# Startup of the first block: how the conditioning columns (adaLN shift and scale) are computed and on which engines

A Trainium2 kernel in Tile, reviewed for correctness before it was run.

## The reference

~~~python
import jax, jax.numpy as jnp
from jax import lax
import numpy as np
D_MODEL = 1024
BATCH = 1
SEQ = 2048
DEPTH = 1
CHUNK = 64
EPS = 1e-6
HEAD_DV = 64
MIX_W = D_MODEL
RET_W = MIX_W // 4
GLA_W = MIX_W // 4
HG_W = MIX_W - RET_W - GLA_W
RET_HEADS = RET_W // HEAD_DV
HG_HEADS = HG_W // HEAD_DV
GLA_HEADS = GLA_W // HEAD_DV
RET_DK = 64
HG_DK = 64
GLA_DK = HEAD_DV // 2
RET_KW = RET_HEADS * RET_DK
HG_FD = HG_HEADS * HG_DK
GLA_KW = GLA_HEADS * GLA_DK
GLA_RANK = 16
GLA_GATE_NORM = 16.0
ROPE_BASE = 10000.0
D_FF = 256 * ((8 * D_MODEL // 3 + 255) // 256)
CONV_W = 3
IN_SIZES = (RET_KW, RET_KW, RET_W, RET_W,
            HG_FD, HG_FD, HG_W, HG_W,
            GLA_KW, GLA_KW, GLA_W, GLA_W, GLA_RANK)
N_IN = sum(IN_SIZES)
kernel_name = "hybrid_ret_hgrn2_gla_convffn_adaln"
def rms_norm(x):
    xf = x.astype(jnp.float32)
    return (xf * lax.rsqrt(jnp.mean(xf * xf, axis=-1, keepdims=True) + EPS)).astype(x.dtype)
def split_heads(t, h):
    b, s, _ = t.shape
    return t.reshape(b, s, h, -1).transpose(0, 2, 1, 3)
def merge_heads(t):
    b, h, s, d = t.shape
    return t.transpose(0, 2, 1, 3).reshape(b, s, h * d)
def rotary(t, pos):
    d = t.shape[-1]
    inv = ROPE_BASE ** (-jnp.arange(0, d, 2, dtype=jnp.float32) / d)
    ang = pos.astype(jnp.float32)[:, None] * inv[None, :]
    cos, sin = jnp.cos(ang).astype(t.dtype), jnp.sin(ang).astype(t.dtype)
    t1, t2 = t[..., : d // 2], t[..., d // 2:]
    return jnp.concatenate([t1 * cos - t2 * sin, t1 * sin + t2 * cos], axis=-1)
def retention_chunkwise(q, k, v, log_gamma):
    out_dtype = v.dtype
    q, k, v = (a.astype(jnp.float32) for a in (q, k, v))
    b, h, t, dk = q.shape
    dv = v.shape[-1]
    n = t // CHUNK
    qc = q.reshape(b, h, n, CHUNK, dk)
    kc = k.reshape(b, h, n, CHUNK, dk)
    vc = v.reshape(b, h, n, CHUNK, dv)
    idx = jnp.arange(CHUNK, dtype=jnp.float32)
    lg = log_gamma[:, None]
    rel = idx[:, None] - idx[None, :]
    decay = jnp.where(rel >= 0, jnp.exp(lg[..., None] * jnp.maximum(rel, 0.0)), 0.0)
    scores = jnp.einsum('bhnid,bhnjd->bhnij', qc, kc) * decay[None, :, None]
    o_intra = jnp.einsum('bhnij,bhnje->bhnie', scores, vc)
    k_dec = jnp.exp(lg * (CHUNK - 1 - idx))
    u = jnp.einsum('bhnjd,bhnje->bhnde', kc * k_dec[None, :, None, :, None], vc)
    chunk_decay = jnp.exp(log_gamma * CHUNK)[None, :, None, None]
    def step(s, u_n):
        return chunk_decay * s + u_n, s
    _, s_prev = lax.scan(step, jnp.zeros((b, h, dk, dv), jnp.float32), jnp.moveaxis(u, 2, 0))
    s_prev = jnp.moveaxis(s_prev, 0, 2)
    q_dec = jnp.exp(lg * (idx + 1.0))
    o_inter = jnp.einsum('bhnid,bhnde->bhnie', qc * q_dec[None, :, None, :, None], s_prev)
    return (o_intra + o_inter).reshape(b, h, t, dv).astype(out_dtype)
def gated_state_chunkwise(q, k, v, log_f):
    out_dtype = v.dtype
    q, k, v, log_f = (a.astype(jnp.float32) for a in (q, k, v, log_f))
    b, h, t, dk = q.shape
    dv = v.shape[-1]
    n = t // CHUNK
    def to_chunks(a):
        return jnp.moveaxis(a.reshape(b, h, n, CHUNK, a.shape[-1]), 2, 0)
    causal = jnp.tril(jnp.ones((CHUNK, CHUNK), dtype=bool))[:, :, None]
    def step(s, inp):
        qn, kn, vn, gn = inp
        cum = jnp.cumsum(gn, axis=2)
        rel = jnp.where(causal, cum[:, :, :, None, :] - cum[:, :, None, :, :], -jnp.inf)
        attn = jnp.einsum('bhid,bhjd,bhijd->bhij', qn, kn, jnp.exp(rel))
        o = jnp.einsum('bhij,bhje->bhie', attn, vn) + jnp.einsum('bhid,bhde->bhie', qn * jnp.exp(cum), s)
        last = cum[:, :, -1:, :]
        s_new = jnp.exp(last[:, :, 0, :])[..., None] * s + jnp.einsum('bhjd,bhje->bhde', kn * jnp.exp(last - cum), vn)
        return s_new, o
    _, o = lax.scan(step, jnp.zeros((b, h, dk, dv), jnp.float32),
                    (to_chunks(q), to_chunks(k), to_chunks(v), to_chunks(log_f)))
    return jnp.moveaxis(o, 0, 2).reshape(b, h, t, dv).astype(out_dtype)
def token_mixer(h, w_in, w_gla_up, b_gla, lb, head_gain, w_out, pos):
    proj = h @ w_in
    offs = np.cumsum(np.array(IN_SIZES))[:-1].tolist()
    (rq, rk, rv, rg, hq, hf, hi, hg, aq, ak, av, ag, alow) = jnp.split(proj, offs, axis=-1)
    log_gamma = jnp.log1p(-(2.0 ** (-5.0 - jnp.arange(RET_HEADS, dtype=jnp.float32))))
    q_r = rotary(split_heads(rq, RET_HEADS), pos)
    k_r = rotary(split_heads(rk, RET_HEADS), pos) * (RET_DK ** -0.5)
    o_r = retention_chunkwise(q_r, k_r, split_heads(rv, RET_HEADS), log_gamma)
    o_r = merge_heads(rms_norm(o_r)) * jax.nn.silu(rg)
    z = split_heads(hf, HG_HEADS).astype(jnp.float32)
    lbh = lb.reshape(HG_HEADS, HG_DK)[None, :, None, :]
    log_f = jnp.logaddexp(jnp.log1p(-lbh) + jax.nn.log_sigmoid(z), jnp.log(lbh))
    key_h = (1.0 - lbh) * jax.nn.sigmoid(-z)
    o_h = gated_state_chunkwise(jax.nn.silu(split_heads(hq, HG_HEADS)), key_h,
                                split_heads(hi, HG_HEADS), log_f)
    o_h = merge_heads(rms_norm(o_h)) * jax.nn.silu(hg)
    g_log = jax.nn.log_sigmoid((alow @ w_gla_up + b_gla).astype(jnp.float32)) / GLA_GATE_NORM
    o_a = gated_state_chunkwise(split_heads(aq, GLA_HEADS),
                                split_heads(ak, GLA_HEADS) * (GLA_DK ** -0.5),
                                split_heads(av, GLA_HEADS), split_heads(g_log, GLA_HEADS))
    o_a = merge_heads(rms_norm(o_a)) * jax.nn.silu(ag)
    o = jnp.concatenate([o_r, o_h.astype(o_r.dtype), o_a.astype(o_r.dtype)], axis=-1) * head_gain
    return o @ w_out
def conv_ffn(h, w_up, conv_w, conv_b, w_down):
    u = h @ w_up
    u = lax.conv_general_dilated(u, conv_w.reshape(CONV_W, 1, 2 * D_FF), window_strides=(1,),
                                 padding=[(CONV_W - 1, 0)], dimension_numbers=('NWC', 'WIO', 'NWC'),
                                 feature_group_count=2 * D_FF) + conv_b
    val, gate = jnp.split(u, 2, axis=-1)
    return (jax.nn.silu(gate) * val) @ w_down
def setup_inputs(seed: int = 0) -> dict:
    key = jax.random.key(seed)
    ks = jax.random.split(key, 15)
    f32 = jnp.float32
    def nrm(k, shape, s):
        return jax.random.normal(k, shape, f32) * s
    return {
        "x": nrm(ks[0], (BATCH, SEQ, D_MODEL), 1.0),
        "c": nrm(ks[1], (BATCH, D_MODEL), 1.0),
        "w_in": nrm(ks[2], (DEPTH, D_MODEL, N_IN), D_MODEL ** -0.5),
        "w_gla_up": nrm(ks[3], (DEPTH, GLA_RANK, GLA_KW), GLA_RANK ** -0.5),
        "b_gla": nrm(ks[4], (DEPTH, GLA_KW), 0.01),
        "lb_logits": nrm(ks[5], (DEPTH, HG_FD), 0.5),
        "head_gain": 1.0 + nrm(ks[6], (DEPTH, MIX_W), 0.02),
        "w_out": nrm(ks[7], (DEPTH, MIX_W, D_MODEL), MIX_W ** -0.5),
        "w_ada": nrm(ks[8], (DEPTH, D_MODEL, 6 * D_MODEL), 0.5 * D_MODEL ** -0.5),
        "b_ada": nrm(ks[9], (DEPTH, 6 * D_MODEL), 0.01),
        "w_up": nrm(ks[10], (DEPTH, D_MODEL, 2 * D_FF), D_MODEL ** -0.5),
        "conv_w": nrm(ks[11], (DEPTH, CONV_W, 2 * D_FF), CONV_W ** -0.5),
        "conv_b": nrm(ks[12], (DEPTH, 2 * D_FF), 0.01),
        "w_down": nrm(ks[13], (DEPTH, D_FF, D_MODEL), D_FF ** -0.5),
        "final_gain": 1.0 + nrm(ks[14], (D_MODEL,), 0.02),
    }
def reference(x, c, w_in, w_gla_up, b_gla, lb_logits, head_gain, w_out, w_ada, b_ada,
              w_up, conv_w, conv_b, w_down, final_gain):
    pos = jnp.arange(x.shape[1], dtype=jnp.int32)
    lb_all = jnp.cumsum(jax.nn.softmax(lb_logits.astype(jnp.float32), axis=0), axis=0)
    lb_all = lb_all - lb_all[0:1]
    c_act = jax.nn.silu(c)
    for l in range(DEPTH):
        mod = (c_act @ w_ada[l] + b_ada[l])[:, None, :]
        sh1, sc1, g1, sh2, sc2, g2 = jnp.split(mod, 6, axis=-1)
        h = rms_norm(x) * (1.0 + sc1) + sh1
        x = x + g1 * token_mixer(h, w_in[l], w_gla_up[l], b_gla[l], lb_all[l], head_gain[l], w_out[l], pos)
        h = rms_norm(x) * (1.0 + sc2) + sh2
        x = x + g2 * conv_ffn(h, w_up[l], conv_w[l], conv_b[l], w_down[l])
    return rms_norm(x) * final_gain
_drawn_inputs = setup_inputs
def setup_inputs(seed=0):
    import zlib
    import numpy as np
    out = dict(_drawn_inputs(seed))
    spreads = {}
    factors = {'b_gla': 25.135,
     'head_gain': 71.122,
     'b_ada': 4.607,
     'conv_b': 106.994,
     'final_gain': 22.307}
    for name, (base, spread) in spreads.items():
        noise = np.random.default_rng([zlib.crc32(name.encode()), seed]).standard_normal(out[name].shape)
        drawn = base * np.exp(spread * noise) if base else spread * noise
        out[name] = __import__('jax').numpy.asarray(drawn.astype(out[name].dtype))
    for name, factor in factors.items():
        out[name] = (out[name] * factor).astype(out[name].dtype)
    return out
~~~

## The kernel before

This version passed the check below.

Parts that the change does not touch are left out, as marked.

~~~python
import heapq
import math
from contextlib import ExitStack
import concourse.bass as bass
import concourse.tile as tile
from concourse import mybir
from concourse._compat import with_exitstack
F32 = mybir.dt.float32
F32R = mybir.dt.float32r
I32 = mybir.dt.int32
U32 = mybir.dt.uint32
AF = mybir.ActivationFunctionType
ALU = mybir.AluOpType
PSUM = bass.MemoryType.PSUM
P = 128
D = 1024
SEQ = 2048
KD = D // P
TB = 512
NB = SEQ // TB
NCH = TB // P
NCHUNK = SEQ // P
NTE, NTL = 6, 2
DFF = 2816
NF = DFF // P
EPS = 1e-6
FCH = [2] * 11
NSB = 2
SB = 2 * TB
ORDER = [("h", 0), ("g", 0), ("h", 1), ("h", 2), ("h", 3), ("r", 0), ("r", 1)]
KTILES = [t for kind, u in ORDER for t in {"h": [2 + u], "g": [6, 7], "r": [u]}[kind]]
V_BADA, V_BGLA, V_LB, V_HG, V_CW, V_CB, V_FG, NV = 0, 48, 49, 53, 61, 193, 237, 245
C_ID, C_CAUS, C_QD, C_KD, C_GC, C_ONE, C_SELH, C_SELG, NC_ = 0, 128, 256, 260, 264, 266, 267, 269, 273
MAGIC = float(0x5F3759DF)
NA4 = 8
NRAW = 2
HOT = 600
CHAIN = 400
AFTER = 200
M512, M272, M256, MF, ML, MT, MO, MS = 0.227, 0.127, 0.12, 0.224, 0.5, 0.44, 1.6, 0.85
LEVEL_GAP = (3.2, 4.2)
POST_GAP = 21.0
LAND = 7.5
FIRST_GAP = 8.0
PAIR_GAP = (5.2, 6.4)
RIDE = (2.4, 7.4, 2), (3.8, 9.0, 2)
STAT_GAP, STAT_LAND, NORM_GAP = 2.4, 3.0, 2.0
class Clock:
# ... lines 49 to 58 left out
    def ride(self, fn, soon, late, n=0):
        ticket = [fn]
        def go():
            if ticket and self.free(n):
                ticket.pop()()
            elif ticket:
                self.riders.append(go)
        def alone():
            if ticket and self.free(n):
                ticket.pop()()
            elif ticket:
                self.at(0.4, alone)
# ... lines 71 to 101 left out
    def _start(self):
        if not self.busy and self.line:
            self.busy = True
            t, step = self.line.pop(0)
            self.at(max(0.0, t - self.t), step)
@with_exitstack
def trunk(ctx, tc, xT, vecs, cvec, cst, rope, msk, wada, win, walow, wgla, wout, wup, wdown, out):
    nc = tc.nc
    pc = ctx.enter_context(tc.tile_pool(name="const", bufs=1))
    pdr = ctx.enter_context(tc.tile_pool(name="scratch", bufs=1, space=bass.MemoryType.DRAM))
    sb = lambda n, b: ctx.enter_context(tc.tile_pool(name=n, bufs=b))
# ... lines 113 to 118 left out
    pu = mix.enter_context(tc.tile_pool(name="unit", bufs=2))
    p1 = mix.enter_context(tc.tile_pool(name="const1", bufs=1))
    pp = ctx.enter_context(tc.tile_pool(name="ps", bufs=1, space=PSUM))
    clock = Clock()
    adv = clock.adv
    def acc_ps(name):
        return pp.tile([P, 512], F32, tag="acc", name=name, bufs=4)
    def lev_ps(name):
        return pp.tile([P, 512], F32, tag="lev", name=name, bufs=2)
# ... lines 128 to 131 left out
    def late_ps(name, hold=2.0):
        clock.take(hold)
        return pp.tile([P, 512], F32, tag="late", name=name, bufs=2)
    def tmp(name, shape=(P, 512)):
        return pt.tile(list(shape), F32, tag="te", name=name, bufs=NTE)
    def late(name):
        return pt.tile([P, 512], F32, tag="tl", name=name, bufs=NTL)
    def small(name, n=8):
        return pc.tile([P, n], F32, tag="sm", name=name, bufs=8)
    V, S, G, T = nc.vector, nc.scalar, nc.gpsimd, nc.tensor
    x0 = [px.tile([P, SB], F32, tag="xy", name=f"x0_{k}", bufs=4) for k in range(KD // 2)]
    for k, t in enumerate(x0):
        S.dma_start(t[:].rearrange("p (a n) -> p a n", a=2), xT[0, :, 2 * k:2 * k + 2, :])
    vec = pc.tile([P, 117], F32, tag="vec", name="vec")
    nc.sync.dma_start(vec[:], vecs[:, 0:117])
    c_all = pc.tile([P, NC_], F32, tag="cst", name="c_all")
    m_all = p1.tile([P, 112], U32, tag="msk", name="m_all")
# ... lines 149 to 154 left out
    def newton(x, y, n):
        V.tensor_scalar(y[:].bitcast(I32), x[:].bitcast(I32), -0.5, MAGIC, op0=ALU.mult, op1=ALU.add)
        a = small("nw", n)
        for _ in range(3):
            V.scalar_tensor_tensor(a[:], y[:], -0.5, y[:], op0=ALU.mult, op1=ALU.mult)
            V.tensor_tensor(a[:], a[:], x[:], op=ALU.mult)
            V.scalar_tensor_tensor(y[:], a[:], 1.5, y[:], op0=ALU.add, op1=ALU.mult)
    oml = p1.tile([P, 4], F32, tag="oml", name="oml")
    lb = p1.tile([P, 4], F32, tag="lb", name="lb")
    lg = vec[:, V_LB:V_LB + 4]
    e = small("lbe", 4)
    V.tensor_tensor(e[:], lg, lg, op=ALU.subtract)
    S.activation(e[:], e[:], AF.Exp)
    r = small("lbr", 4)
    V.reciprocal(r[:], e[:])
    V.tensor_tensor(e[:], e[:], r[:], op=ALU.mult)
    V.tensor_tensor(lb[:], e[:], e[:], op=ALU.subtract)
    V.tensor_scalar(oml[:], lb[:], -1.0, 1.0, op0=ALU.mult, op1=ALU.add)
    c_act = pa.tile([P, D], F32, tag="a4k", name="c_act")
    c_row = pt.tile([KD, P], F32, tag="te", name="c_row", bufs=NTE)
    nc.sync.dma_start(c_row[:], cvec.rearrange("o (k p) -> (o k) p", p=P))
    mod = pc.tile([P, 48], F32, tag="mod", name="mod")
    bada1 = vec[:, V_BADA:V_BADA + 48]
    for g in (1, 4):
        V.tensor_scalar(bada1[:, 8 * g:8 * g + 8], bada1[:, 8 * g:8 * g + 8], 1.0, None, op0=ALU.add)
    def ada_load(m, early):
        if early:
            raw = pa.tile([P, D], F32, tag="a4k", name=f"wada{m}")
        else:
            raw = pw.tile([P, D], F32, tag="wraw", name=f"wada{m}", bufs=NRAW)
        nc.sync.dma_start(raw[:], wada[m])
        return raw
    def ada(m, raw=None):
        if raw is None:
            raw = ada_load(m, False)
        V.tensor_tensor_reduce(raw[:], raw[:], c_act[:], 1.0, bada1[:, m:m + 1], op0=ALU.mult, op1=ALU.add,
                               accum_out=mod[:, m:m + 1])
        if m == 47:
            held[0] -= 1
    held = [1]
    def room(n):
        while held[0] + n > NA4:
            yield 1.0
        held[0] += n
    SH1, SC1, G1, SH2, SC2, G2 = (mod[:, i * 8:i * 8 + 8] for i in range(6))
    kept = {}
    def keep(key, t):
        kept[key] = pdr.tile([P, t.shape[-1]], F32, tag=f"kept{key}", name=f"kept{key}")
# ... lines 203 to 210 left out
    def ada_next():
        if loaded:
            pinned(lambda: ada(*loaded.pop()))
        m = later.pop(0) if later else None
        if m is not None:
            raw = p1.tile([P, D], F32, tag="wada", name=f"wada{m}", bufs=1)
            nc.sync.dma_start(raw[:], wada[m])
            loaded.append((m, raw))
    def piece(src, name, key, both=False, ahead=50, tags=(("whi", 3), ("wlo", 3)), parts=None, n=1024):
        ada_next()
        with tc.high_priority(offset=ahead):
            hi, lo = (pw.tile([P, 1024], F32R, tag=t, name=n + name, bufs=bufs) for n, (t, bufs) in zip("hl", tags))
# ... lines 223 to 226 left out
            raw = pw.tile([P, 1024], F32, tag="wraw", name="r" + name, bufs=NRAW)
            if parts:
                for dst, part in parts(raw):
                    nc.sync.dma_start(dst, part)
            else:
                nc.sync.dma_start(raw[:], src)
# ... lines 233 to 246 left out
    HALVES = [slice(0, TB // 2), slice(TB // 2, TB)]
    ready = {}
    def cf_gemm(name, i, parts=(slice(0, TB),)):
        if name in ready:
            return ready.pop(name)
        hi, lo = piece(win[i], name, f"i{i}")
        ps = acc_ps("ps" + name)
# ... lines 254 to 259 left out
    def tf_gemm(name, i):
        if name in ready:
            return ready.pop(name)
        pss = [acc_ps(f"ps{name}_{j}") for j in range(NCH // 2)]
        for half in range(2):
# ... lines 265 to 277 left out
        pss = [acc_ps(f"ps{name}_{c}") for c in range(NCH)]
        for n, ks in enumerate((range(0, 3), range(3, 6), range(6, 8))):
            def parts(raw):
                t = raw[:, 0:272 * len(ks)].rearrange("p (k n) -> p k n", n=272)
                for half in range(2):
                    own = [k for k in ks if k // 4 == half]
                    if own:
                        a, m = own[0], len(own)
                        yield t[:, a - ks[0]:a - ks[0] + m, 0:256], \
                            win[i + half][:, (a % 4) * 256:(a % 4 + m) * 256].rearrange("p (k n) -> p k n", n=256)
                yield t[:, :, 256:272], walow[:, ks[0]:ks[-1] + 1, :]
            hi, lo = piece(None, f"{name}_{n}", f"v{n}", parts=parts, n=272 * len(ks))
            for c in range(NCH):
                cs = slice(c * P, (c + 1) * P)
                for k in ks:
                    sl = slice((k - ks[0]) * 272, (k - ks[0] + 1) * 272)
                    split3(pss[c][:, 0:272], (h[k][:, 0, cs], h[k][:, 1, cs]), (hi[:, sl], lo[:, sl]), k == 0, k == KD - 1)
                adv(3 * len(ks) * M272)
        return pss
    def tf512(name, i):
        pss = [acc_ps(f"ps{name}_{c}") for c in range(NCH)]
        for q4 in range(4):
            half, sub = q4 // 2, q4 % 2
            src = win[i + half:i + half + 3:2][:, :, sub * 512:(sub + 1) * 512].rearrange("a p n -> p a n")
            ada_next()
            with tc.high_priority(offset=50):
                raw = pw.tile([P, 2, 512], F32, tag="wraw", name=f"r{name}_{q4}", bufs=NRAW)
                nc.sync.dma_start(raw[:], src)
                hi = pw.tile([P, 2, 512], F32R, tag="whi", name=f"h{name}_{q4}")
                lo = pw.tile([P, 2, 512], F32R, tag="wlo", name=f"l{name}_{q4}")
                S.copy(hi[:], raw[:])
                key = f"t{i}_{q4}l"
                flat = lo[:].rearrange("p a n -> p (a n)")
                if key in kept:
                    nc.sync.dma_start(flat.bitcast(F32), kept[key][:])
                else:
                    marked(V.tensor_tensor(lo[:], raw[:], hi[:], op=ALU.subtract))
                    keep(key, flat)
            for c in range(NCH):
                cs = slice(c * P, (c + 1) * P)
                for kk in range(2):
                    k = half * 4 + sub * 2 + kk
                    sl = slice(kk * 256, (kk + 1) * 256)
                    split3(pss[c][:].rearrange("p (a n) -> p a n", a=2), (h[k][:, 0, cs], h[k][:, 1, cs]),
                           (hi[:, :, sl], lo[:, :, sl]), k == 0, k == KD - 1)
                    adv(3 * M512)
        return pss
    def rstd(acc, name, bc, then, bank=None, gap=4.5):
        bank = bank or late_ps
        def first():
            p = bank("ss" + name)
            for c in range(NCH):
                tiled(p[:, c:c + 1], acc[:, c * P:(c + 1) * P], ones)
            x, r = small("ms" + name, NCH), small("rs" + name, NCH)
            with tc.high_priority(offset=CHAIN):
                V.tensor_scalar(x[:], p[:, 0:NCH], 1.0 / D, EPS, op0=ALU.mult, op1=ALU.add)
                newton(x, r, NCH)
            clock.at(gap, lambda: second(r))
        def second(r):
            p = bank("bc" + name)
            for c in range(NCH):
                T.matmul(p[:, c * P:(c + 1) * P], r[:, c:c + 1].to_broadcast([P, P]), ident, start=True, stop=True)
            S.copy(bc, p[:])
            then()
        return first
    def sumsq(acc, x, k, name, sl=slice(0, TB), first=None, room=None):
        if k == 0 if first is None else first:
            S.activation(acc[:, sl], x[:, sl], AF.Square)
        else:
            sq = (room or late)(f"sq{name}{k}")
            S.activation(sq[:, sl], x[:, sl], AF.Square)
            V.tensor_tensor(acc[:, sl], acc[:, sl], sq[:, sl], op=ALU.add)
    def new_acc(name):
        return px.tile([P, TB], F32, tag="ssacc", name="sa" + name, bufs=1)
    def scaled(t, bc, k):
        V.scalar_tensor_tensor(t, t, SC1[:, k:k + 1], bc, op0=ALU.mult, op1=ALU.mult)
    def high(t, k, name):
        h[k] = ph.tile([P, 2, TB], F32R, tag="h", name=f"ha{name}{k}", bufs=8)
        S.activation(h[k][:, 0, :], t, AF.Identity, bias=SH1[:, k:k + 1])
    def low(t, k):
        V.scalar_tensor_tensor(h[k][:, 1, :], t, SH1[:, k:k + 1], h[k][:, 0, :], op0=ALU.add, op1=ALU.subtract)
    xs = {}
    bc1 = {}
    done = set()
    def x_tile(name, k):
        if k % 2 == 0:
            pair[0] = px.tile([P, SB], F32, tag="xy", name=name, bufs=4)
        return pair[0][:, (k % 2) * TB:(k % 2 + 1) * TB]
    pair = [None]
    def new_bc1(b):
        return px.tile([P, TB], F32, tag="bc1", name=f"bc1_{b}", bufs=1)
    def keep_going(bank, n):
        for _ in range(n):
            T.matmul(bank[:, 0:256], ident, c_all[:, 0:256], start=True, stop=True, skip_group_check=True)
    def startup():
        x, W, pending = [], {}, []
        for k in range(KD):
            x.append(x0[k // 2][:, (k % 2) * TB:(k % 2 + 1) * TB])
        raws = {}
        def weight(name, i):
            if name in "fq":
                raw = pw.tile([P, 1024], F32, tag="wraw", name="r" + name, bufs=NRAW)
            else:
                raw = p1.tile([P, 1024], F32, tag="qbd", name="r" + name, bufs=3)
            nc.sync.dma_start(raw[:], win[i])
            if name == "v1":
                t = [pa.tile([P, 1024], F32R, tag="a4k", name=n + name) for n in "hl"]
            else:
                t = [pw.tile([P, 1024], F32R, tag="w" + n, name=n[0] + name) for n in ("hi", "lo")]
            W[name] = [*t, raw, i]
        def cast(name):
            S.copy(W[name][0][:], W[name][2][:])
        def low_part(name):
            hi, lo, raw, i = W[name]
            V.tensor_tensor(lo[:], raw[:], hi[:], op=ALU.subtract)
        halves = {}
        def low_sum(name, j):
            hi, lo, raw, i = W[name]
            sl = slice(j * 512, (j + 1) * 512)
            ps = halves[name, j] = lev_ps(f"low{name}{j}")
            T.matmul(ps[:], ident, raw[:, sl], start=True, stop=False)
            T.matmul(ps[:], minus[:], hi[:, sl], start=False, stop=True)
        def low_out(name, j):
            S.copy(W[name][1][:, j * 512:(j + 1) * 512], halves.pop((name, j))[:])
        def cond(m):
            ada(m, raws.pop(m))
        def load(*ms):
            for m in ms:
                raws[m] = ada_load(m, True)
        load(8)
        weight("f", 1)
        load(0, 9)
        weight("q", 0)
        load(1)
        weight("v0", 2)
        load(10, 2, 11)
        pc_ = late_ps("ct")
        T.transpose(pc_[:, 0:KD], c_row[:], ident[0:KD, 0:KD])
        cs, cc = small("csig", KD), small("ccol", KD)
        S.activation(cs[:], pc_[:, 0:KD], AF.Sigmoid)
        V.tensor_tensor(cc[:], pc_[:, 0:KD], cs[:], op=ALU.mult)
        cb = [lev_ps(f"cb{j}") for j in range(2)]
        for k in range(KD):
            tiled(cb[k // 4][:, (k % 4) * P:(k % 4 + 1) * P], cc[:, k:k + 1].to_broadcast([P, P]), ident)
        minus = pt.tile([P, P], F32R, tag="te", name="minus", bufs=NTE)
        for j in range(2):
            V.tensor_copy(c_act[:, j * 512:(j + 1) * 512], cb[j][:])
        ps = late_ps("ssn1_0")
        for k in range(KD):
            sq = tmp(f"sqn1_0_{k}")
            S.activation(sq[:], x[k], AF.Square)
            for c in range(NCH):
                for g in range(0, P, 32):
                    T.matmul(ps[g:g + 32, c:c + 1], sq[:, c * P + g:c * P + g + 32], ones, start=k == 0 and c == 0,
                             stop=k == KD - 1 and c == NCH - 1, skip_group_check=True)
        S.mul(minus[:], ident, -1.0)
        cond(8)
        ms, r = small("msn1_0", NCH), small("rsn1_0", NCH)
        V.tensor_scalar(ms[:], ps[:, 0:NCH], 1.0 / D, EPS, op0=ALU.mult, op1=ALU.add)
        newton(ms, r, NCH)
        cast("f")
        low_sum("f", 0)
        bc = bc1[0] = new_bc1(0)
        ps = late_ps("bcn1_0")
        for c in range(NCH):
            tiled(ps[:, c * P:(c + 1) * P], r[:, c:c + 1].to_broadcast([P, P]), ident)
        cond(0)
        S.copy(bc[:], ps[:])
        low_out("f", 0)
        cast("q")
        pf, pq = acc_ps("pshfh0_0"), acc_ps("pshqh0_0")
        pv = [acc_ps(f"psvgh0_0_{j}") for j in range(NCH // 2)]
        def put(kind, k, w):
            two = (0, 1) if w == 0 else (0,)
            if kind in "fq":
                sl = slice(k * P, (k + 1) * P)
                for p in two:
                    T.matmul((pf if kind == "f" else pq)[:], W[kind][w][:, sl], h[k][:, p, :],
                             start=k == 0 and w == 0 and p == 0, stop=k == KD - 1 and w == 1, skip_group_check=True)
            else:
                sl = slice((k % 4) * 256, (k % 4 + 1) * 256)
                for c in range(NCH):
                    for p in two:
                        T.matmul(pv[c // 2][:, (c % 2) * 256:(c % 2) * 256 + 256], h[k][:, p, c * P:(c + 1) * P],
                                 W[f"v{k // 4}"][w][:, sl], start=k == 0 and w == 0 and p == 0 and c % 2 == 0,
                                 stop=k == KD - 1 and w == 1 and c % 2 == 1, skip_group_check=True)
        def flush():
            for q in list(pending):
                if (q[0] if q[0] in "fq" else f"v{q[1] // 4}") in parts[q[2]]:
                    pending.remove(q)
                    put(*q)
        plan = [((3, 12), (9,), (1,), None, ()), ((4, 13), (10,), (2,), "v0", ("v0",)), ((5, 14), (11,), (3,), None, ()),
                ((6, 15), (12,), (4,), "v1", ("v1",)), ((7,), (13,), (5,), None, ()), ((), (14,), (6,), None, ()),
                ((), (15,), (7,), None, ()), ((), (), (), None, ())]
        parts = {"f", "q"}, {"f"}
        for k, (ld, first, then, wl, wc) in enumerate(plan):
            load(*ld)
            if k == 1:
                weight("v1", 3)
            scaled(x[k], bc[:], k)
            high(x[k], k, "0_")
            if k == 0:
                low_sum("f", 1)
                low_out("f", 1)
                for j in range(2):
                    low_sum("q", j)
                    low_out("q", j)
                parts[1].add("q")
            for name in wc:
                cast(name)
                parts[0].add(name)
            for m in first:
                cond(m)
            low(x[k], k)
            for m in then:
                cond(m)
            if wl:
                low_part(wl)
                parts[1].add(wl)
            pending += [(kind, k, w) for w in (0, 1) for kind in "fqv"]
            flush()
        assert not pending
        ready["hfh0_0"], ready["hqh0_0"], ready["vgh0_0"] = pf, pq, pv
        return W
    def norm1_stat(b):
        acc = new_acc(f"n1_{b}")
        xr, sq = {}, {}
        def part(k):
            if k > 1 and k - 2 in sq:
                pinned(lambda: V.tensor_tensor(acc[:], acc[:], sq[k - 2][:], op=ALU.add))
            if 0 < k <= KD:
                to = acc
                if k > 1:
                    to = sq[k - 1] = late(f"sqn1_{b}_{k - 1}")
                S.activation(to[:], xr[k - 1][:], AF.Square)
            if k < KD:
                xr[k] = tmp(f"x{b}_{k}")
                nc.sync.dma_start(xr[k][:], xT[b, :, k, :])
        for k in range(KD + 2):
            clock.at(2.0 * k, lambda k=k: part(k))
        bc1[b] = new_bc1(b)
        clock.ride(rstd(acc, f"n1_{b}", bc1[b][:], lambda: done.add(("n1", b)), gap=14.0), 30.0, 34.0)
    def norm1_h(b):
        clock.until(lambda: ("n1", b) in done)
        for k in range(KD):
            t = tmp(f"xn{b}_{k}")
            nc.sync.dma_start(t[:], xT[b, :, k, :])
            scaled(t[:], bc1[b][:], k)
            high(t[:], k, f"{b}_")
            low(t[:], k)
    def new_qbd(name, n=64):
        q = p1.tile([P, 2, TB], F32, tag="qbd", name="qb" + name, bufs=3)
# ... lines 530 to 532 left out
    states = [p1.tile([P, 64], F32, tag=f"S{i}", name=f"S{i}") for i in range(7)]
    qc = p1.tile([P, 2, TB // 2], F32, tag="qc", name="qc")
    kc_ = p1.tile([P, TB], F32, tag="kc", name="kc")
    def tok_tiles(name):
        return (pu.tile([P, NCH, P], F32, tag="v", name="v" + name, bufs=3),
                pu.tile([P, NCH, P], F32, tag="sg", name="sg" + name, bufs=3))
# ... lines 539 to 556 left out
    def post(o, sg, name):
        o8 = o[:].rearrange("p c (h e) -> p (c h) e", e=64)
        sq = late("osq" + name)
        S.activation(sq[:], o[:].rearrange("p c e -> p (c e)"), AF.Square)
        ms = small("oms" + name)
        V.tensor_reduce(ms[:], sq[:].rearrange("p (a e) -> p a e", e=64), axis=mybir.AxisListType.X, op=ALU.add)
        V.tensor_scalar(ms[:], ms[:], 1.0 / 64, EPS, op0=ALU.mult, op1=ALU.add)
        rs = small("ors" + name)
        newton(ms, rs, 8)
        V.tensor_tensor(o8, o8, rs[:].unsqueeze(2).to_broadcast([P, 8, 64]), op=ALU.mult)
        marked(V.tensor_tensor(o[:], o[:], sg[:], op=ALU.mult))
    def transposed(b, pos, o, name):
# ... lines 569 to 571 left out
        oT = pa.tile([P, 2, TB], F32R, tag="a4k", name="oT" + name)
        g = vec[:, V_HG + pos:V_HG + pos + 1]
        with tc.high_priority(offset=CHAIN):
            S.activation(oT[:, 0, :], ps[:], AF.Copy, scale=g)
            V.scalar_tensor_tensor(oT[:, 1, :], ps[:], g, oT[:, 0, :], op0=ALU.mult, op1=ALU.subtract)
        oTs[b][pos] = oT
# ... lines 578 to 594 left out
    def carry(b, Sst, us, decay):
        Sc = pu.tile([P, 8, 64], F32, tag="Sc", name="Sc", bufs=2)
# ... lines 597 to 606 left out
    LEVELS = [1, 2, 4, 8, 16, 32]
    EOFF = {2: 0, 4: 256, 8: 384, 16: 448, 32: 480, 64: 496}
# ... lines 609 to 617 left out
    def gated(name, b, ui, pos, kq, q, decay, subs, qk, sel):
# ... lines 619 to 624 left out
        for i, _ in enumerate(subs):
            at = pa.tile([P, 8 * P], F32, tag="a4k", name=f"at{name}_{i}")
            G.memset(at[:], 0.0)
            attns.append(at)
            near = pu.tile([P, 8, 32], F32, tag="rope" if i else "near", name=f"near{name}_{i}", bufs=1)
# ... lines 630 to 717 left out
        kT = pu.tile([P, NCH, P], F32, tag="kT", name="kT" + name, bufs=1)
# ... lines 719 to 730 left out
        us = pu.tile([P, NCH, 2, 64], F32, tag="us", name="us" + name, bufs=1)
# ... lines 732 to 738 left out
        for i, (rows, v, sg) in enumerate(subs):
            if i:
                yield RIDE[1]
            o = pu.tile([P, NCH, P], F32, tag="o", name=f"o{name}_{i}", bufs=3)
# ... lines 743 to 760 left out
    def unit_h(b, u, pos):
        nm = f"h{b}_{u}"
        kq = pu.tile([P, TB], F32, tag="k", name="k" + nm, bufs=3)
        f = pu.tile([P, TB], F32, tag="f", name="f" + nm, bufs=3)
        e = pu.tile([P, TB], F32, tag="e", name="e" + nm)
# ... lines 766 to 769 left out
        V.tensor_scalar(f[:], sf[:], oml[:, u:u + 1], lb[:, u:u + 1], op0=ALU.mult, op1=ALU.add)
        S.activation(kq[:], sn[:], AF.Copy, scale=oml[:, u:u + 1])
        ps = cf_gemm("hq" + nm, 4 * u)
        sq = tmp("sq" + nm)
# ... lines 774 to 791 left out
    alow = p1.tile([P, KD, 32], F32R, tag="alow", name="alow")
    gup = p1.tile([32, P], F32, tag="gup", name="gup")
    def gla_weights():
        raw = pt.tile([P, KD, 16], F32, tag="te", name="alraw", bufs=NTE)
# ... lines 796 to 801 left out
    def unit_g(b, pos):
        nm = f"g{b}"
        kq = pu.tile([P, TB], F32, tag="k", name="k" + nm, bufs=3)
        f = pu.tile([P, TB], F32, tag="f", name="f" + nm, bufs=3)
        e = pu.tile([P, TB], F32, tag="e", name="e" + nm)
# ... lines 807 to 829 left out
        z, t = tmp("z" + nm), tmp("zt" + nm)
        S.activation(z[:], ps[:], AF.Identity, bias=vec[:, V_BGLA:V_BGLA + 1])
        V.scalar_tensor_tensor(t[:], z[:], -1.0, z[:], op0=ALU.mult, op1=ALU.max)
        S.activation(t[:], t[:], AF.Exp, scale=-1.0)
        S.activation(t[:], t[:], AF.Ln, bias=ones)
        V.scalar_tensor_tensor(t[:], z[:], 0.0, t[:], op0=ALU.min, op1=ALU.subtract)
        S.activation(f[:], t[:], AF.Exp, scale=1.0 / 16)
# ... lines 837 to 851 left out
    def unit_r(b, r, pos):
        nm = f"r{b}_{r}"
        if r == 0:
            rots[b] = pu.tile([P, NCH, 2, 32], F32, tag="rope", name="rope" + nm, bufs=1)
            nc.sync.dma_start(rots[b][:], rope[b])
        cos, sin = (rots[b][:, :, i, :] for i in range(2))
        kk = pu.tile([P, NCH, P], F32, tag="kk", name="kk" + nm)
        kc = pu.tile([P, TB], F32, tag="k", name="kc" + nm, bufs=3)
        q = p1.tile([P, 2, TB], F32, tag="qbd", name="q" + nm, bufs=3)
# ... lines 861 to 882 left out
    def retention(nm, b, r, pos, a, kk, kc, q, vsg):
# ... lines 884 to 891 left out
        qn = pu.tile([P, TB], F32, tag="f", name="qn" + nm, bufs=3)
        with tc.high_priority(offset=CHAIN):
            S.copy(kc[:], kps[:])
            S.copy(q[:, 0, :], qps[:])
            S.activation(qn[:], qps[:], AF.Copy, scale=gc)
        ps = late_ps("u" + nm)
        for c in range(NCH):
# ... lines 899 to 904 left out
        at = pa.tile([P, 8 * P], F32, tag="a4k", name="at" + nm)
# ... lines 906 to 919 left out
        o = pu.tile([P, NCH, P], F32, tag="o", name="o" + nm, bufs=3)
        qd = c_all[:, C_QD + 2 * r:C_QD + 2 * r + 2]
        with tc.high_priority(offset=CHAIN):
            for hh, ps in enumerate(pss):
                S.activation(o[:, :, hh * 64:hh * 64 + 64], ps[:, 0:256].rearrange("p (c e) -> p c e", e=64), AF.Copy,
                             scale=qd[:, hh:hh + 1])
        with tc.high_priority(offset=AFTER):
# ... lines 927 to 937 left out
    x1d = {(b, m): pdr.tile([P, TB], F32, tag=f"x1d{b}_{m}", name=f"x1d{b}_{m}") for b in range(NB) for m in range(KD)}
    h2d = {(b, m): pdr.tile([P, TB], F32, tag=f"h2d{b}_{m}", name=f"h2d{b}_{m}") for b in range(NB) for m in range(KD)}
    gs = {(s, i, k): pdr.tile([P, TB], F32, tag=f"gs{s}_{i}_{k}", name=f"gs{s}_{i}_{k}")
          for s in range(NSB) for i in range(1, 8) for k in range(NF // 2)}
    sums = {}
    def new_sums(key):
        n = f"sums{key[0]}{key[1]}"
        sums[key] = pdr.tile([P, 4, 512], F32, tag=n, name=n)
        return sums[key]
    def weight_sums(kind, n):
        src = wdown if kind == "d" else wup
        all_done()
        t1, t2, t3 = (px.tile([P, SB], F32, tag="xy", name=f"ws{kind}{n}_{i}", bufs=4) for i in range(3))
# ... lines 951 to 965 left out
    def in_turn(*steps):
        waiting.extend(steps)
        def go():
            if waiting:
                pinned(waiting.pop(0))
        for i, _ in enumerate(steps):
            clock.at(LAND + 2.0 * i, go)
    def all_done():
        while waiting:
            waiting.pop(0)()
    def out_piece(b, half, i):
        return piece(wout[half * 4 + i], f"wo{b}_{half}_{i}", f"o{half * 4 + i}",
# ... lines 978 to 1010 left out
    def out_finish(b, after_pieces=None, begun=(), own=None):
# ... lines 1012 to 1014 left out
        bc = px.tile([P, TB], F32, tag="bc2", name=f"bc2_{b}", bufs=1)
        def part(m):
            nc.sync.dma_start(x1d[b, m][:], rows[m])
            t = rows[m] if b == NB - 1 else tmp(f"t2_{b}_{m}")[:]
            V.scalar_tensor_tensor(t, rows[m], SC2[:, m:m + 1], bc[:], op0=ALU.mult, op1=ALU.mult)
            S.activation(t, t, AF.Identity, bias=SH2[:, m:m + 1])
            nc.sync.dma_start(h2d[b, m][:], t)
            if m == KD - 1:
                done.add(("n2", b))
        def then():
            if b == NB - 1:
                with tc.high_priority(offset=-100):
                    for m in range(KD):
                        part(m)
                return
            for m in range(KD):
                clock.at(NORM_GAP * m, lambda m=m: part(m))
        clock.at(6.0, rstd(acc, f"n2_{b}", bc[:], then if b else lambda: put_off.append(then), gap=8.0 if b < NB - 1 else 10.0))
    nth = {"w4": 0}
# ... lines 1034 to 1036 left out
    def hc_tile(name):
        pool, tag, bufs, whole = hc_room.pop(0)
        if whole:
            t = (pool or pg).tile([P, 2, 512], F32R, tag=tag, name=name, bufs=bufs)
            return t[:, 0, :], t[:, 1, :]
        hi, lo = (pool.tile([P, 512], F32R, tag=tag, name=n + name, bufs=bufs) for n in "hl")
        return hi[:], lo[:]
    def w4_tile(name):
        tag, bufs = take("w4", W4)
        return pw.tile([P, 1024], F32R, tag=tag, name=name, bufs=bufs)
    R_H, R_HC, R_A4 = [(ph, "h", 8, True)] * 8, [(None, "hc", 8, True)] * 8, [(pa, "a4k", NA4, True)] * NA4
    R_T = [(pt, "te", NTE, False)] * 3 + [(pt, "tl", NTL, False)]
# ... lines 1049 to 1054 left out
    def low_inputs(s, tile):
        B = {}
# ... lines 1057 to 1072 left out
    def early_sums(k):
        all_done()
        t1, t2 = (px.tile([P, SB], F32, tag="xy", name=f"es{k}_{i}", bufs=4) for i in range(2))
# ... lines 1076 to 1078 left out
        def op(i, src):
            made[i, k] = pdr.tile([P, TB], F32, tag=f"made{i}_{k}", name=f"made{i}_{k}")
            nc.sync.dma_start(made[i, k][:], src)
        t3 = px.tile([P, SB], F32, tag="xy", name=f"es{k}_2", bufs=4)
# ... lines 1083 to 1106 left out
    PE, DVE, ACT, SP = (getattr(mybir.EngineType, n) for n in ("PE", "DVE", "Activation", "SP"))
# ... lines 1108 to 1124 left out
    for b in range(NB):
# ... lines 1126 to 1130 left out
        for i, (kind, u) in enumerate(ORDER):
# ... lines 1132 to 1135 left out
            if b and i:
# ... lines 1137 to 1139 left out
                n = {1: [0, 0, 0, 0, 2, 2, 2], 2: [0, 1, 2, 2, 2, 2, 2], 3: [0, 0, 1, 1, 1, 1, 1]}[b][i]
                job += [lambda: weight_sums(*jobs.pop(0))] * n
                for n, fn in enumerate(job):
                    clock.at((30.0 if i == 1 else 14.0 if (b, i) == (1, 4) else 0.1) + (LAND + 5.0) * n, fn)
# ... lines 1144 to 1147 left out
            if b == 1 and i == 3:
                ada_next()
                assert not later
                clock.until(lambda: put_off)
                put_off.pop()()
            if i == 0 and b:
                clock.until(lambda: None not in oTs[b - 1])
# ... lines 1155 to 1157 left out
        else:
            B = low_inputs(0, tmp)
        clock.until(lambda: None not in oTs[b][:4])
        out_half(b, 0)
    with tc.high_priority(offset=300):
        A = {}
# ... lines 1164 to 1178 left out
    pg = ctx.enter_context(tc.tile_pool(name="gemm", bufs=1, reuse_waits="tile"))
    def t2k(name):
        return pg.tile([P, 512], F32, tag="t2k", name=name, bufs=4)
    def t2s(name):
        return pg.tile([P, 512], F32, tag="t2s", name=name, bufs=2)
    def t2m(name):
        return pg.tile([P, 512], F32, tag="t2m", name=name, bufs=3)
    def raw_half(src, name):
        t = pg.tile([P, 512], F32, tag="graw", name=name, bufs=4)
# ... lines 1188 to 1227 left out
    t2d = [pdr.tile([P, TB], F32, tag=f"t2d{k}", name=f"t2d{k}") for k in range(4)]
# ... lines 1229 to 1260 left out
    def conv(s, u, t, y):
        cw = vec2[:, 3 * t:3 * t + 3]
        S.activation(y[:], u[:, 2:SB + 2], AF.Identity, bias=vec2[:, V_CB - V_CW + t:V_CB - V_CW + t + 1], scale=cw[:, 2:3])
        V.scalar_tensor_tensor(y[:], u[:, 1:SB + 1], cw[:, 1:2], y[:], op0=ALU.mult, op1=ALU.add)
        V.scalar_tensor_tensor(y[:], u[:, 0:SB], cw[:, 0:1], y[:], op0=ALU.mult, op1=ALU.add)
# ... lines 1266 to 1268 left out
    def up_second(st):
# ... lines 1270 to 1277 left out
        yv = px.tile([P, SB], F32, tag="xy", name="yv" + nm, bufs=4)
        conv(s, uv, f, yv)
        yg = px.tile([P, SB], F32, tag="xy", name="yg" + nm, bufs=4)
# ... lines 1281 to 1297 left out
    def up_first(s, f, A, B, before, begun=None):
        nm = f"{s}_{f}"
        X, Y = begun or ((late_ps if s and not f else acc_ps)("X" + nm), lev_ps("Y" + nm))
        Z = acc_ps("Z" + nm)
        uv, ug = (pg.tile([P, SB + 16], F32, tag="u", name=n + nm, bufs=3) for n in ("uv", "ug"))
# ... lines 1303 to 1332 left out
    def up_stage(s, A, B, begun=None):
        before = None
        for f in range(NF):
            if f:
                with tc.high_priority(offset=150):
                    A = up_weights(s, f)
            before = up_first(s, f, A, B, before, None if f else begun)
        up_second(before)
    BLOCK = {1: (0, 0), 2: (0, 1), 4: (1, 1), 5: 0, 6: 1, 7: 2, 3: 3}
    INTO = {1: [(0, 0)], 2: [(0, 0)], 6: [(1, 0)], 5: [(1, 0), (1, 4)], 7: [(1, 4)], 4: [(0, 4)], 3: [(1, 0)]}
    WHOLE = {2, 4, 5, 3}
    TURN = (1, 2, 6, 7, 4, 5, 3)
    def down_rows(s):
        y = {}
        for m in range(0, 6, 2):
            t = pg.tile([P, SB + 16], F32, tag="u", name=f"y{s}_0_{m}", bufs=3)
# ... lines 1349 to 1370 left out
    def last_operands(s):
        r = []
        for k in range(NF // 2):
            nm = f"{s}_3_{k}"
            with tc.high_priority(offset=60):
                ra = raw_half(sums["d", k][:, BLOCK[3], :], "rd" + nm)
                at = pa.tile([P, 1024], F32R, tag="a4k", name="dA" + nm) if k < 8 else w4_tile("dA" + nm)
                A = split(ra, at[:, 0:512], at[:, 512:1024])
                rb = t2k("rb" + nm)
                nc.sync.dma_start(rb[:], gs[s, 3, k][:])
                bt = ph.tile([P, 2, 512], F32R, tag="h", name="dB" + nm, bufs=8) if k < 8 else \
                    pg.tile([P, 2, 512], F32R, tag="hc", name="dB" + nm, bufs=8)
                r.append((A, split(rb[:], bt[:, 0, :], bt[:, 1, :])))
        return r
    def last_product(s, y, acc):
# ... lines 1386 to 1407 left out
        def norm(t, p, sq, banks):
            cols = slice(t * n, (t + 1) * n)
            def first():
                sums_of(p, t, sq, False)
                if t:
                    keep_going(acc_ps("idle"), 10)
                x, r = small(f"msn3_{t}", 2), small(f"rsn3_{t}", 2)
                with tc.high_priority(offset=HOT):
                    V.tensor_scalar(x[:], p[:, 0:2], 1.0 / D, EPS, op0=ALU.mult, op1=ALU.add)
# ... lines 1417 to 1447 left out
    def down_stage(s, between):
        X = [acc_ps(f"dX{s}_{p}") for p in range(4)]
        y = None
        accs = [px.tile([P, TB], F32, tag=t, name=f"n3a{s}_{h}", bufs=1) for h, t in enumerate(("ssacc", "bc2"))]
        for i in TURN:
# ... lines 1453 to 1460 left out
            for k in range(NF // 2):
                nm = f"{s}_{i}_{k}"
                with tc.high_priority(offset=60):
# ... lines 1464 to 1471 left out
                    bt = pg.tile([P, 2, 512], F32R, tag="hc", name="dB" + nm, bufs=8)
                    B = split(rb[:], bt[:, 0, :], bt[:, 1, :])
# ... lines 1474 to 1490 left out
            if i == 4:
                bc = px.tile([P, TB], F32, tag="bc1", name=f"n3b{s}_0", bufs=1)
                down_norm(s, 0, y, accs[0], bc, acc_ps)
        bc = px.tile([P, TB], F32, tag="ssacc", name=f"n3b{s}_1", bufs=1)
# ... lines 1495 to 1498 left out
    halo = pg.tile([P, 2 * NF + 4, 2], F32, tag="halo", name="halo")
    vec2 = pg.tile([P, NV - V_CW], F32, tag="vec2", name="vec2")
# ... lines 1501 to 1513 left out
    B = {}
    ahead = up_inputs(B)
    down_stage(0, ahead)
    A = up_weights(1, 0)
# ... lines 1518 to 1597 left out
def _build(arrays):
    import concourse.bacc as bacc
    nc = bacc.Bacc("TRN2", target_bir_lowering=False, num_devices=1)
    aps = [nc.dram_tensor(n, a.shape, mybir.dt.from_np(a.dtype), kind="ExternalInput").ap()
           for n, a in arrays.items()]
    out = nc.dram_tensor("out", (NB, P, KD, TB), F32, kind="ExternalOutput").ap()
# ... lines 1604 to 1615 left out
~~~

## The change

During startup the Vector engine computes every conditioning column with a fused multiply-reduce of 1024 elements, while it also scales, splits and normalises the first block. The change moves four of the shift columns, 4 to 7, off that engine. GpSimd multiplies the weight tile by the broadcast condition in place, ScalarE sums the products through its accumulator output, and a second ScalarE instruction adds the `b_ada` column into `mod`. The values are meant to be the same, with less Vector work in front of the first matmuls.

~~~diff
--- before.py
+++ after.py
@@ -399,8 +399,14 @@
             T.matmul(ps[:], minus[:], hi[:, sl], start=False, stop=True)
         def low_out(name, j):
             S.copy(W[name][1][:, j * 512:(j + 1) * 512], halves.pop((name, j))[:])
         def cond(m):
+            if m in (4, 5, 6, 7):
+                raw, part = raws.pop(m), small(f"cond{m}", 1)
+                G.tensor_tensor(raw[:], raw[:], c_act[:], op=ALU.mult)
+                S.activation(raw[:], raw[:], AF.Copy, accum_out=part[:])
+                S.activation(mod[:, m:m + 1], part[:], AF.Identity, bias=bada1[:, m:m + 1])
+                return
             ada(m, raws.pop(m))
         def load(*ms):
             for m in ms:
                 raws[m] = ada_load(m, True)
~~~

## The check

The check is the build for the chip, then a run in the instruction-level simulator with its race detector on. The run must end, and the outputs must be finite and agree with the reference within bounds. The ways it can end:

A. it passes
B. a data race: two accesses to the same memory (SBUF, PSUM or DRAM) that nothing orders, a PSUM bank conflict among them
C. a semaphore race: a wait that different increments can meet, or an increment or clear that is not ordered with a wait and can change what the wait sees
D. deadlock or hang: instructions wait on each other for ever, whether the build finds the cycle, the simulator stops, or the run times out
E. NaN or inf turns up in an output or on the way
F. wrong values: finite, but they differ from the reference by more than the check allows
G. a read of memory that was never written or still holds another tile's data, or an access out of bounds
H. the build refuses the kernel: no space, an operand or instruction that the hardware rules do not allow, or a check of the builder such as low-precision accumulation
I. the chip stops the program with an error

## The review, before the run

**Formula.** The old path is `V.tensor_tensor_reduce(raw, raw, c_act, 1.0, bada1[:, m:m + 1], op0=mult, op1=add, accum_out=mod[:, m:m + 1])`, which is bias plus the sum of products. The new path forms the products, then `part` as their sum, then `Identity(part) + bada1[:, m]`. Columns 4..7 belong to `SH1 = mod[:, 0:8]`. The "+1" loop touches only groups 1 and 4, columns 8..15 and 32..39, so no offset is lost. The side effect in `ada` is `if m == 47: held[0] -= 1`, which these columns never reach.

**Who calls it.** In `plan`, columns 4, 5, 6 and 7 appear only in the `then` slots of k = 3, 4, 5 and 6. They are loaded at k = 1, 2, 3 and 4, so `raws.pop(m)` always finds its tile. Column k+1 is produced in trip k, before `high(x[k+1], ...)` and `low(x[k+1], ...)` read `SH1[:, k+1]`.

**Ordering of `raw`.** DMA writes it, GpSimd rewrites it, and ScalarE reads and rewrites it in place. All accesses go through one tile, so the framework places the waits. The slot's release now depends on ScalarE rather than the Vector engine. Both in-place operations are elementwise with identical patterns, so no element is read after it is overwritten.

**Ordering of `part` and `mod`.** `part` is written by the accumulator output and read by the next ScalarE instruction. Same-engine program order alone would not make that safe: the Trainium skill's VectorE page reports stale reads of exactly such an accumulator output. Here the dependency is tracked and gets a semaphore, as existing ScalarE pairs such as `Exp` then `Ln` on `t` already rely on. `mod[:, m]` is now written by ScalarE and read by ScalarE (`high`) and Vector (`low`). Vector's neighbouring writes, columns 12..15, are disjoint bytes.

**Slots of `a4k` (8).** The first eight are `c_act` and columns 8, 0, 9, 1, 10, 2, 11. At k = 3, after `load(6, 15)`, the slots hold `c_act`, 12, 4, 13, 5, 14, 6, 15, which is full.
- `cast("v1")` needs a slot for its high tile; Vector's `cond(12)` frees one and depends on nothing from the cast.
- `low_part("v1")` then needs a slot, which the new `cond(4)` frees. It depends only on its DMA, `c_act` and a small tile, so no cycle forms. A cast without a slot does not stop the scheduler from issuing other ready ScalarE work, unless ScalarE is held to the written order.
- `load(7)` at k = 4 is served by `cond(13)` or `cond(5)`.

**Slots of `sm` (8).** Four extra `[P, 1]` tiles fit the `[P, 8]` slot size. Each lives for two ScalarE instructions. The earlier `csig`, `ccol`, `ms`, `r` and `nw` are all released without needing anything from `cond`. The next small tiles come after startup.

**Operand rules.** GpSimd touches only SBUF here: `raw` and `c_act` are both pool tiles of 128 by 1024 fp32. `Copy` is given no tensor bias, and `Identity` takes a `[P, 1]` bias as `high` does. Everything is fp32, so no low-precision accumulation arises. GpSimd and two-input Vector instructions can block each other on the shared port; that costs time only.

**Uninitialised reads.** `part` is never cleared. This matters only if `accum_out` added to the old contents of memory. The skill's activation-table page says results add into the engine's accumulator, and the VectorE page treats writing it out as a separate write. `part` should therefore be overwritten. This is the place that deserves the least trust, together with whether the builder accepts `accum_out` on `Copy`.

**Numerics.** An fp32 sum of 1024 products in another order, with the bias added last instead of first, moves the shift by rounding only.

**PSUM.** No bank is touched by the change.

A 90%, B 1%, C 1%, D 2%, E 1%, F 2%, G 1%, H 2%, I 0%

Forecast: A

## The result

The version passed the check. It also gave the right result on a Trainium2 chip.

## An earlier try

An earlier version of this change deadlocked:

~~~text
DeadlockException: Deadlock detected!
Tile nearg0_0_1246 (needed by I-1247, InstMemset from kernel.py::636) is waiting for a slot of tag 'near' of pool 'unit' (bufs=1); all of that tag's slots are held by nearh0_0_0_950.
Tile qbh0_1_1744 (needed by I-1745, InstMemset from kernel.py::537) is waiting for a slot of tag 'qbd' of pool 'const1' (bufs=3); all of that tag's slots are held by qbg0_1017, qbh0_0_879, rv1_638.
Tile lv1_641 (needed by I-718, InstTensorTensor from kernel.py::392) is waiting for a slot of tag 'a4k' of pool 'a4' (bufs=8); all of that tag's slots are held by c_act_107, hv1_640, wada13_636, wada14_682, wada15_710, wada4_634, wada5_680, wada6_708.
If the tiles on a line above must be live at the same time, raise bufs= for their tag or give some of them another tag.
  line 1617, in kernel: nc = _build(arrays)
  line 1610, in _build: with tile.TileContext(nc) as tc:
~~~

From that version to this one:

~~~diff
--- before.py
+++ after.py
@@ -467,20 +467,20 @@
                         T.matmul(pv[c // 2][:, (c % 2) * 256:(c % 2) * 256 + 256], h[k][:, p, c * P:(c + 1) * P],
                                  W[f"v{k // 4}"][w][:, sl], start=k == 0 and w == 0 and p == 0 and c % 2 == 0,
                                  stop=k == KD - 1 and w == 1 and c % 2 == 1, skip_group_check=True)
         def flush():
             for q in list(pending):
                 if (q[0] if q[0] in "fq" else f"v{q[1] // 4}") in parts[q[2]]:
                     pending.remove(q)
                     put(*q)
         plan = [((3, 12), (9,), (1,), None, ()), ((4, 13), (10,), (2,), "v0", ("v0",)), ((5, 14), (11,), (3,), None, ()),
-                ((6, 15), (12,), (), "v1", ("v1",)), ((7,), (13, 4), (), None, ()), ((), (14, 5), (), None, ()),
-                ((), (15, 6), (), None, ()), ((), (7,), (), None, ())]
+                ((6, 15), (12,), (4,), "v1", ("v1",)), ((7,), (13,), (5,), None, ()), ((), (14,), (6,), None, ()),
+                ((), (15,), (7,), None, ()), ((), (), (), None, ())]
         parts = {"f", "q"}, {"f"}
         for k, (ld, first, then, wl, wc) in enumerate(plan):
             load(*ld)
             if k == 1:
                 weight("v1", 3)
             scaled(x[k], bc[:], k)
             high(x[k], k, "0_")
             if k == 0:
                 low_sum("f", 1)
~~~

## Why

**Slots of `a4k` (the riskiest place).** The earlier try decides it. Its only difference is `plan`, with the same GpSimd/ScalarE body in `cond`.

By code order, trip k = 3 starts with `load(6, 15)`, and the eight slots hold `c_act` and columns 12, 4, 13, 5, 14, 6, 15. `cast("v1")` then writes the high tile. `cond(12)` on the Vector engine frees a slot for it. That leaves `c_act`, the high tile and columns 4, 5, 6, 13, 14, 15, exactly the holders in the report's `a4k` line. The waiter is the low tile of `low_part("v1")`, also in trip 3.

In the earlier plan trip 3 had `()` for `then`. Every holder's last access therefore came after the waiter:
- columns 13 and 4 in trip 4;
- columns 14 and 5 in trip 5;
- columns 15 and 6 in trip 6;
- the high tile and `c_act` later still.

No access ahead of `low_part` in the code could free a slot, and work behind it did not come to the rescue.

The passing plan has `((6, 15), (12,), (4,), "v1", ("v1",))`. The loop runs `for m in then:` before `if wl:`, so `cond(4)` stands ahead of the waiter. It needs its DMA, `c_act` and one small tile, none of which depends on `low_part`.

Even if every engine kept strict code order, no cycle closes in this trip. ScalarE does `high(x[3])`, the cast, then `cond(4)`'s two activations. Vector does `scaled`, `cond(12)`, `low`, then `low_part`.

**The other two lines of the report.** They fit a consequence of the first. One holder that `qbh0_1` waits for is `rv1`, whose last reader is `low_part("v1")` itself; the other two are tiles of units `h0_0` and `g0`, which `ORDER` puts before `h0_1`. `nearg0_0` waits for a tile of unit `h0_0`, which precedes it. There the tile numbers show that the holders were made before the waiters; the last accesses of the unit tiles lie in lines left out. In the `a4k` line the printed code shows that the waiter precedes every release.

**Column before use.** `high(x[k], k, "0_")` takes `SH1[:, k:k + 1]` as its bias. With columns 4 to 7 in the `then` slots, trip k produces column k + 1, one trip before its reader. The earlier plan had `(13, 4)` in the `first` slot of trip 4, and `high(x[4], ...)` stands ahead of that. It would have read `mod[:, 4]` before any write, and likewise for 5, 6 and 7. The build stopped first, so this second slip was not run.

**The sum.** If `accum_out` had added to the old contents of `part`, never-written memory or the bytes of an earlier small tile would have been read. The finite, matching output rules that out. It also shows that the builder takes `AF.Copy` with an accumulator output and that bias-last rounding stays within bounds.

**In-place `raw`.** DMA, the GpSimd multiply and the ScalarE copy use one tile, so tracked dependencies order them. The race detector found nothing.

**What is not settled.** The report does not show why neither `cond(13)` nor `cond(4)` gave its slot back while `low_part` waited, although the builder had gone far ahead elsewhere. More slots for `a4k` were not run. Whether the change saves time is not shown.

## On a chip

The stated run on a Trainium2 chip gave the right result. It showed no sign of one hazard here: the ScalarE accumulator output `part` being read by the next ScalarE instruction in the code. One right run does not prove that the hazard is absent; the tracked wait is what guards against it. That hazard rests on the stale reads without a semaphore reported in the VectorE page cited in the review. The cost of GpSimd and Vector contending for the shared port is not shown by either run.

## The review in hindsight

The forecast was right. The deciding step was the slot count: "At k = 3, after `load(6, 15)`, the slots hold `c_act`, 12, 4, 13, 5, 14, 6, 15, which is full", followed by "`low_part("v1")` then needs a slot, which the new `cond(4)` frees". That is the very place where the earlier try deadlocked, and the list agrees with the tool's once the high tile has taken the slot of column 12. The check that each column is produced a trip before `high` reads it was also needed, and the earlier plan fails it.

One sentence is weak, as it leaves its own condition open: "A cast without a slot does not stop the scheduler from issuing other ready ScalarE work, unless ScalarE is held to the written order." The conclusion does not need it, because `high(x[3])` stands ahead of the cast and `cond(12)` runs on another engine. The earlier try shows that relying on later work to overtake a blocked instruction can fail.

The review gave the least trust to `part` and `accum_out`. The tighter place was `a4k`, where no slot is spare and the order of `then` before `wl` carries the trip.

## What to carry to other kernels

When a reduction is moved to other engines or to another place in a schedule, list the holders of each full tag at every first write of a tile of that tag, old or new. Check that some holder's last access comes before that write in code order or, if it comes later, can run without it as `cond(12)` does for `cast("v1")`, and that this access needs nothing from the waiter. A release on another engine is no proof: in the earlier try the releases of columns 4, 5 and 6 stood on ScalarE while the waiter stood on Vector. Do not count on the scheduler to pull a later release forward: the earlier try deadlocked with releasing work standing behind the waiter. When a producer moves between slots of a software-pipelined loop, check also that it still precedes the reader inside the trip.
